# A change to a kernel

A Trainium2 kernel in Tile. Each change is traced through the code before it is run; then its result is given, and at the end why.

## The inputs

From the reference program:

~~~python
D_MODEL = 1024
BATCH = 1
SEQ = 512
DEPTH = 1
GRID_W = 64
CTX_LEN = 256
N_MIXERS = 2
EPS = 1e-6
GLA_HEADS = 4
GLA_KDIM = D_MODEL // 2
GLA_VDIM = D_MODEL
GLA_KHEAD = GLA_KDIM // GLA_HEADS
GLA_VHEAD = GLA_VDIM // GLA_HEADS
GLA_GATE_RANK = 16
GLA_GATE_NORM = 16.0
GLA_CHUNK = 64
POOL_WINDOWS = (2, 4, 8, 16)
POOL_GROUP = D_MODEL // len(POOL_WINDOWS)
N_EXPERTS = 16
N_EXPERT_GROUPS = 4
EXPERTS_PER_GROUP = N_EXPERTS // N_EXPERT_GROUPS
TOP_K = 2
D_EXPERT = D_MODEL // 2
kernel_name = 'hybrid_gla_pool_moe_prefix_dit'
_drawn_inputs = setup_inputs
def setup_inputs(seed: int = 0) -> dict:
    key = jax.random.key(seed)
    ks = jax.random.split(key, 24)
    n_gla = len(range(0, DEPTH, N_MIXERS))
    n_pool = len(range(1, DEPTH, N_MIXERS))
    f32 = jnp.float32
    def nrm(k, shape, fan):
        return jax.random.normal(k, shape, f32) * (fan ** -0.5)
    def rnd(k, shape, s):
        return jax.random.normal(k, shape, f32) * s
    return {
        'x': rnd(ks[0], (BATCH, SEQ, D_MODEL), 1.0),
        'c': rnd(ks[1], (BATCH, D_MODEL), 1.0),
        'ctx': rnd(ks[2], (BATCH, CTX_LEN, D_MODEL), 1.0),
        'c_ctx': rnd(ks[3], (D_MODEL,), 1.0),
        'norm1_g': 1.0 + rnd(ks[4], (DEPTH, D_MODEL), 0.02),
        'norm2_g': 1.0 + rnd(ks[5], (DEPTH, D_MODEL), 0.02),
        'w_mod': 0.5 * nrm(ks[6], (DEPTH, D_MODEL, 6 * D_MODEL), D_MODEL),
        'b_mod': rnd(ks[7], (DEPTH, 6 * D_MODEL), 0.02),
        'gla_w_in': nrm(ks[8], (n_gla, D_MODEL, 2 * GLA_KDIM + 2 * GLA_VDIM), D_MODEL),
        'gla_w_gate_a': nrm(ks[9], (n_gla, 2, D_MODEL, GLA_GATE_RANK), D_MODEL),
        'gla_w_gate_b': nrm(ks[10], (n_gla, 2, GLA_GATE_RANK, GLA_KDIM), GLA_GATE_RANK),
        'gla_b_gate': rnd(ks[11], (n_gla, 2, GLA_KDIM), 0.1),
        'gla_norm_g': 1.0 + rnd(ks[12], (n_gla, GLA_VHEAD), 0.02),
        'gla_w_out': nrm(ks[13], (n_gla, GLA_VDIM, D_MODEL), GLA_VDIM),
        'pool_w': nrm(ks[14], (n_pool, len(POOL_WINDOWS), POOL_GROUP, POOL_GROUP), POOL_GROUP),
        'pool_b': rnd(ks[15], (n_pool, len(POOL_WINDOWS), POOL_GROUP), 0.02),
        'pool_scale': 1.0 + rnd(ks[16], (n_pool, D_MODEL), 0.1),
        'w_router': nrm(ks[17], (D_MODEL, N_EXPERTS), D_MODEL),
        'b_router': rnd(ks[18], (N_EXPERTS,), 0.01),
        'w_gate_e': nrm(ks[19], (DEPTH, N_EXPERTS, D_MODEL, D_EXPERT), D_MODEL),
        'w_up_e': nrm(ks[20], (DEPTH, N_EXPERTS, D_MODEL, D_EXPERT), D_MODEL),
        'w_down_e': nrm(ks[21], (DEPTH, N_EXPERTS, D_EXPERT, D_MODEL), D_EXPERT),
        'final_g': 1.0 + rnd(ks[22], (D_MODEL,), 0.02),
    }
def setup_inputs(seed=0):
    import zlib
    import numpy as np
    out = dict(_drawn_inputs(seed))
    spreads = {}
    factors = {'c_ctx': 2.894,
     'norm1_g': 3.648,
     'gla_b_gate': 3.54,
     'gla_norm_g': 18.005,
     'final_g': 7.833,
     'norm2_g': 8.0,
     'b_router': 6.634}
    for name, (base, spread) in spreads.items():
        noise = np.random.default_rng([zlib.crc32(name.encode()), seed]).standard_normal(out[name].shape)
        drawn = base * np.exp(spread * noise) if base else spread * noise
        out[name] = jnp.asarray(drawn.astype(out[name].dtype))
    for name, factor in factors.items():
        out[name] = (out[name] * factor).astype(out[name].dtype)
    return out
~~~

## The kernel

This version passes the check below. Parts that the changes do not touch are left out, as marked.

~~~python
from contextlib import ExitStack
import concourse.bass as bass
import concourse.tile as tile
from concourse import mybir
from concourse._compat import with_exitstack
from concourse.masks import make_identity
F32 = mybir.dt.float32
F32R = mybir.dt.float32r
BF16 = mybir.dt.bfloat16
I32 = mybir.dt.int32
U8 = mybir.dt.uint8
AF = mybir.ActivationFunctionType
OP = mybir.AluOpType
AX = mybir.AxisListType
PSUM = bass.MemoryType.PSUM
P = 128
D = 1024
T = 512
TC = 256
NT = T // P
H = 4
EPS = 1e-6
GN = 1.0 / 16.0
QS = 128.0 ** -0.5
NE = 16
DE = 512
@with_exitstack
def dit_kernel(ctx: ExitStack, tc: tile.TileContext, I, out):
    nc = tc.nc
    V, S, G, PE = nc.vector, nc.scalar, nc.gpsimd, nc.tensor
    pool = lambda **k: ctx.enter_context(tc.tile_pool(**k))
    cst = pool(name="cst", bufs=1)
    rs = pool(name="rs", bufs=3)
    cv = pool(name="cv", bufs=3)
    stg = pool(name="stg", bufs=2)
    htl = pool(name="htl", bufs=1, side="right")
    pa = pool(name="pa", bufs=6, space=PSUM)
    pb = pool(name="pb", bufs=2, space=PSUM)
    dram = pool(name="dram", bufs=1, space=bass.MemoryType.DRAM)
    def bank(p=None):
        p = p or pa
        return p.tile([P, 512], F32, tag="bk", name="bk")
    def mm3(o, ah, al, bh, bl, first, last):
        PE.matmul(o, ah, bh, start=first, stop=False)
        PE.matmul(o, ah, bl, start=False, stop=False)
        PE.matmul(o, al, bh, start=False, stop=last)
    def split(hi, lo, full, eng=None):
        S.copy(hi, full)
        (eng or V).tensor_sub(lo, full, hi.bitcast(F32))
    S.preload_act_table_set("natural_log_exp_and_others")
    glctx = ExitStack()
    hctx = ExitStack()
    gl = glctx.enter_context(tc.tile_pool(name="gl", bufs=1))
    htc_pool = hctx.enter_context(tc.tile_pool(name="htc", bufs=1, side="right"))
    unit = lambda n, w=2048, dt=F32: gl.tile([P, w], dt, name=n)
    glt = lambda n, shape, dt=F32: gl.tile([P] + shape, dt, name=n)
    A = [unit(f"A{k}") for k in range(3)]
    B = [unit("B0", 4096), cst.tile([P, 2048], F32, name="B1")]
    C = [unit(f"C{k}", 3088) for k in range(2)]
# ... lines 60 to 65 left out
    raw = gl.tile([32, P], F32, name="raw")
# ... lines 67 to 69 left out
    ident = cst.tile([P, P], F32, name="ident")
# ... lines 71 to 78 left out
    def load_mod(ch):
        for s in range(2):
            t = wmb[(2 * ch + s) % 6].rearrange("p (k n) -> p k n", k=8)
            nc.sync.dma_start(t, wm[:, :, s * 1024 + ch * 256:s * 1024 + ch * 256 + 256])
            wmA.append(t)
        if ch % 2 == 0:
            wk.append(stg.tile([P, 4, 512], F32, tag="st", name="st"))
        nc.sync.dma_start(wk[-1][:, 2 * (ch % 2):2 * (ch % 2) + 2], win[:, 2 * ch:2 * ch + 2, 512:1024])
# ... lines 87 to 99 left out
    def polish(y, v, t, n):
        for _ in range(n):
            V.tensor_mul(t, y, y)
            V.scalar_tensor_tensor(t, t, -0.5, v, op0=OP.mult, op1=OP.mult)
            V.scalar_tensor_tensor(y, t, 1.5, y, op0=OP.add, op1=OP.mult)
    def rsqrt(y, ss, n, inv, tag, bias=EPS, act=True):
        v, t = (rs.tile([P, n], F32, tag=tag + x, name="rs" + x) for x in "vt")
        V.tensor_scalar(v, ss, inv, bias, op0=OP.mult, op1=OP.add)
        if act:
            l = rs.tile([P, n], F32, tag=tag + "l", name="rsl")
# ... lines 110 to 112 left out
        else:
            h = rs.tile([P, n], I32, tag=tag + "h", name="rsh")
# ... lines 115 to 117 left out
    xT = [B[1].rearrange("p (k t) -> p k t", k=8), B[0].rearrange("p (k t) -> p k t", k=8)]
    rstd1 = glt("rstd1", [6])
    ss1 = glt("ss1", [6])
    hhl, hll = (htl.tile([P, 8, T], F32R, name=n) for n in ("hhl", "hll"))
    junk = hll[:, 0:2].rearrange("p k t -> p (k t)")
    jk = glt("jk", [256], BF16)
    for u in range(3):
        for n in range(2):
            S.activation(junk, xu[u][:, n], AF.Square, accum_out=ss1[:, 2 * u + n:2 * u + n + 1])
        rsqrt(rstd1[:, 2 * u:2 * u + 2], ss1[:, 2 * u:2 * u + 2], 2, 1.0 / D, "a")
        for n in range(2):
            V.tensor_scalar(xu[u][:, n], xu[u][:, n], rstd1[:, 2 * u + n:2 * u + n + 1], None, op0=OP.mult)
        for k2 in range(4):
            pt = bank()
            ptv = pt.rearrange("p (k t) -> p k t", k=2)
            for k in range(2):
                for n in range(2):
                    kt = 2 * k2 + k
                    PE.transpose(ptv[:, k, n * P:(n + 1) * P], xu[u][:, n, kt * P:(kt + 1) * P], ident)
            dst = xT[0][:, 2 * k2:2 * k2 + 2] if u == 0 else xT[1][:, 2 * k2:2 * k2 + 2, (u - 1) * 256:u * 256]
            (S.copy if k2 % 2 else V.tensor_copy)(dst, ptv)
    vecs = glt("vecs", [26])
    pg = bank(pb)
    PE.transpose(pg[:, 0:26], raw[0:26, :], ident[0:26, 0:26])
    V.tensor_copy(vecs, pg[:, 0:26])
    V.tensor_scalar(vecs[:, 8:16], vecs[:, 8:16], 1.0, None, op0=OP.add)
    ng = glt("ng", [2])
    V.tensor_scalar(ng, vecs[:, 24:26], 0.5, None, op0=OP.mult)
    sh1, a1 = glt("sh1", [8, 2]), glt("a1", [8, 2])
    hhc, hlc = (htc_pool.tile([P, 8, TC], F32R, name=n) for n in ("hhc", "hlc"))
    mp = glt("mp", [2, P])
    for ch in range(4):
        pm = bank(pb)
        for kt in range(8):
# ... lines 152 to 158 left out
        pt = bank(pb)
        PE.transpose(pt[:, 0:P], mp[:, ch % 2], ident)
        pv = pt[:, 0:P].rearrange("p (s j v) -> p s j v", s=2, j=2)
        ks = slice(2 * ch, 2 * ch + 2)
        vb = lambda o: vecs[:, o + 2 * ch:o + 2 * ch + 2].unsqueeze(2).to_broadcast([P, 2, 2])
        V.tensor_add(sh1[:, ks], pv[:, 0, :, 0:2], vb(0))
        V.tensor_add(a1[:, ks], pv[:, 1, :, 0:2], vb(8))
        V.tensor_mul(a1[:, ks], a1[:, ks], vb(16))
        for kt in range(2 * ch, 2 * ch + 2):
            for v, (hh, hl) in enumerate(((hhl, hll), (hhc, hlc))):
                f = xT[1 - v][:, kt]
                V.tensor_scalar(f, f, a1[:, kt, v:v + 1], sh1[:, kt, v:v + 1], op0=OP.mult, op1=OP.add)
                split(hh[:, kt], hl[:, kt], f)
    mrd = dram.tile([8, 512], F32, name="mrd")
    h2d = dram.tile([T, D], F32, name="h2d")
    accd = dram.tile([T + P, D], F32, name="accd")
    mrow = glt("mrow", [512])
    m2 = [0, None]
    def mod2(stage):
        h_, kt = divmod(m2[0], 8)
# ... lines 179 to 186 left out
        st = stage if stage is not None else stg.tile([P, 4, 512], F32, tag="st", name="st")
# ... lines 188 to 196 left out
    def adv(b):
        while b > 0 and bg:
            c = next(bg[0], None)
            if c is None:
                bg.pop(0)
            else:
                b -= c
    def load_w(src, k0):
        t = stg.tile([P, 4, 512], F32, tag="st", name="st")
        nc.sync.dma_start(t, src[:, k0:k0 + 4])
        return t
    def conv(st, k, eng=None):
        wh = cv.tile([P, 2, 512], F32R, tag="wh", name="wh")
        wl = cv.tile([P, 2, 512], F32R, tag="wl", name="wl")
        split(wh, wl, st[:, k:k + 2], eng)
        return wh, wl
    def proj(col, lat_w, ctx_t, lat_t, sts=None, budget=0.0, mods=()):
        nl = 4 if (lat_w or lat_t) else 0
        ps = [bank() for _ in range(nl + (2 if ctx_t else 0))]
        for u in range(2):
            st = sts[u] if sts else load_w(win[:, :, col:col + 512], 4 * u)
            for k2 in range(2):
                wh, wl = conv(st, 2 * k2)
                for k in range(2):
                    kt = 4 * u + 2 * k2 + k
                    for n in range(nl):
                        if lat_w:
                            mm3(ps[n], wh[:, k, n * P:(n + 1) * P], wl[:, k, n * P:(n + 1) * P],
                                hhl[:, kt], hll[:, kt], kt == 0, kt == 7)
                        else:
                            mm3(ps[n], hhl[:, kt, n * P:(n + 1) * P], hll[:, kt, n * P:(n + 1) * P],
                                wh[:, k], wl[:, k], kt == 0, kt == 7)
                    for n in range(2 if ctx_t else 0):
                        mm3(ps[nl + n], hhc[:, kt, n * P:(n + 1) * P], hlc[:, kt, n * P:(n + 1) * P],
                            wh[:, k], wl[:, k], kt == 0, kt == 7)
                adv(budget)
                for m in mods[2 * (2 * u + k2):2 * (2 * u + k2) + 2]:
                    mod2(m)
        return ps
    kT = A[0].rearrange("p (h t) -> p h t", h=4)
    kc = A[1][:, 0:1024].rearrange("p (n d) -> p n d", n=2)
    qT = A[2].rearrange("p (h t) -> p h t", h=4)
    ps = proj(512, True, True, False, sts=wk)
# ... lines 240 to 252 left out
        for k2 in range(4):
# ... lines 254 to 260 left out
    GF = C[0][:, 0:3072].rearrange("p (h t) -> p h t", h=4)
    GB = C[1].rearrange("p (h t) -> p h t", h=4)
# ... lines 263 to 265 left out
    slot = [0]
    def gate(ps, dst, sh):
        tmp = gtmp[:, slot[0] % 4]
        slot[0] += 1
        if sh is not None:
            tmp = tmp.rearrange("p (a n) -> p a n", a=sh)
        S.activation(tmp, ps, AF.Abs)
        S.activation(tmp, tmp, AF.Exp, scale=-1.0)
        S.activation(tmp, tmp, AF.Ln, bias=1.0)
        V.scalar_tensor_tensor(dst, ps, 0.0, tmp, op0=OP.min, op1=OP.subtract)
# ... lines 276 to 295 left out
    def scans():
        V.tensor_copy(tot[:, 1], GB[:, :, 256:769:128])
        for h in range(H):
            V.tensor_tensor_scan(GF[:, h], smask, GF[:, h], 0.0, op0=OP.mult, op1=OP.add)
            V.tensor_tensor_scan(GB[:, h, 0:768], GB[:, h, 0:768], smask, 0.0, op0=OP.add, op1=OP.mult)
            yield 2.1
        V.tensor_copy(tot[:, 0], GF[:, :, 255:768:128])
        V.tensor_add(tot[:, 1], tot[:, 1], GB[:, :, 255:768:128])
        S.activation(dec, tot, AF.Exp, scale=GN)
# ... lines 305 to 308 left out
    ps = proj(0, True, False, False, budget=4.8, mods=[m2s[j % 3] for j in range(8)])
# ... lines 310 to 314 left out
    def ctx_keys():
        V.tensor_scalar(tot16, tot[:, 0, :, 0], GN, None, op0=OP.mult)
        for h in range(H):
            S.activation(ec[:, 0, h], GF[:, h, 0:TC], AF.Exp, scale=-GN, bias=tot16[:, h:h + 1])
        S.activation(ec[:, 1], GB[:, :, 0:TC], AF.Exp, scale=GN)
        for z in range(2):
            for n in range(2):
                pt = bank(pb)
                for h in range(H):
                    PE.transpose(pt[:, h * P:(h + 1) * P], ec[:, z, h, n * P:(n + 1) * P], ident)
                V.tensor_mul(kcd[:, z, n], pt, kc[:, n])
                yield 0.6
# ... lines 327 to 338 left out
    def lvl_ps(Kt, Qt, off, w):
        ps = bank(pb)
        pv = ps[:, 0:8 * w].rearrange("p (a c i) -> p a c i", a=2, c=4)
        for a in range(2):
            for c in range(4):
                for q4 in range(4):
                    j0 = c * P + 32 * q4
                    i0 = c * P + (off(q4))
                    PE.matmul(pv[32 * q4:32 * q4 + 32, a, c], Kt[:, a, j0:j0 + 32], Qt[:, a, i0:i0 + w],
                              start=True, stop=True, tile_position=(0, 32 * q4))
        return pv
    def levels():
# ... lines 351 to 355 left out
        for l in range(6, -1, -1):
            m = 1 << l
            nb = 256 // m
            for hp in range(2):
# ... lines 360 to 362 left out
                Q, K = blk(w[:, 0]), blk(w[:, 1])
# ... lines 364 to 395 left out
        ps = proj(1024 + half * 512, False, True, True, budget=6.0)
# ... lines 397 to 403 left out
    srg = srp.tile([P, 4, 1024], F32, name="srg")
    half = lambda t, k: t[:, k * 1024:(k + 1) * 1024].rearrange("p (h e) -> p h e", h=4)
    SF = [half(A[1], 0), half(A[0], 0), half(A[0], 1), half(A[2], 0)]
    SB = [half(F0, 1), half(F0, 0), half(A[2], 1), half(A[1], 1)]
    for z, st in ((0, SF[0]), (1, SB[3])):
# ... lines 409 to 457 left out
        ps = proj(2048 + half_ * 512, False, False, True, budget=5.5, mods=() if half_ else [None, sh_] * 4)
# ... lines 459 to 465 left out
    wou = [load_w(wo[:, :, 0:512], 4 * u) for u in range(2)]
    wou.append(B[1].rearrange("p (k n) -> p k n", k=4))
    nc.sync.dma_start(wou[2], wo[:, 0:4, 512:1024])
    for c in range(4):
        og = srg[:, c]
        ss = rs.tile([P, 4], F32, tag="oss", name="oss")
        rr = rs.tile([P, 4], F32, tag="orr", name="orr")
        pss = []
        for hp in range(2):
            ps = bank().rearrange("p (a e) -> p a e", a=2)
            pss.append(ps)
            for a in range(2):
                h = 2 * hp + a
                tk = slice(c * P, (c + 1) * P)
                PE.matmul(ps[:, a], Sa[:, h, c], vl[:, c, h * 256:(h + 1) * 256], start=True, stop=False)
                PE.matmul(ps[:, a], Qf[:, h, tk], SF[c][:, h], start=False, stop=False)
                PE.matmul(ps[:, a], Qb[:, h, tk], SB[c][:, h], start=False, stop=True)
            for a in range(2):
                S.activation(jk, ps[:, a], AF.Square, accum_out=ss[:, 2 * hp + a:2 * hp + a + 1])
# ... lines 485 to 488 left out
        for k4 in range(2):
            pt = bank(pb).rearrange("p (k t) -> p k t", k=4)
            for k in range(4):
                PE.transpose(pt[:, k], og[:, (4 * k4 + k) * P:(4 * k4 + k + 1) * P], ident)
            for k in range(2):
                sel = slice(4 * k4 + k, 4 * k4 + k + 3, 2)
                hi = hhl[:, sel, c * P:(c + 1) * P]
                lo = hll[:, sel, c * P:(c + 1) * P]
                src = pt[:, k:k + 3:2]
                S.activation(hi, src, AF.Identity, scale=ng[:, k:k + 1])
                V.scalar_tensor_tensor(lo, src, ng[:, k:k + 1], hi.bitcast(F32), op0=OP.mult, op1=OP.subtract)
    glctx.close()
    rt = pool(name="rt", bufs=1, reuse_waits="tile")
    mo = pool(name="mo", bufs=2, reuse_waits="tile")
    sm = pool(name="sm", bufs=1, reuse_waits="tile")
    su = [sm.tile([P, 2048], F32, name="su%d" % k) for k in range(7)]
    R = lambda n, shape, dt=F32: rt.tile([P] + shape, dt, name=n)
    NX, NY = 3, 2
    g1b = R("g1b", [D])
    xgb = [mo.tile([P, D], F32, tag="xg", name="xg", bufs=NX) for _ in range(NX)]
    sh2b, a2b = xgb[1:3]
    x1T = [None] * 4
    xrb = [su[3][:, k * 512:k * 512 + 512] for k in range(4)]
    rowb = lambda k: mrd[2 * k:2 * k + 2, :].rearrange("(o a) n -> o (a n)", o=1).partition_broadcast(P)
    raw2 = rt.tile([24, P], F32, name="raw2")
    nc.scalar.dma_start(raw2[0:16, :], mrd[2:6, :].rearrange("a (k p) -> (a k) p", p=P))
# ... lines 515 to 519 left out
    n2b = mo.tile([P, D], F32, tag="t4", name="n2b", bufs=NY)
# ... lines 521 to 524 left out
    nc.scalar.dma_start(brb, I["b_router"].rearrange("(o e) -> o e", o=1).partition_broadcast(P))
    G.memset(xgb[0], 0.0)
    nc.scalar.dma_start(accd[T:T + P, :], xgb[0])
    m2T, wra, lb = R("m2T", [24]), R("wra", [8, NE]), R("lb", [NE])
    pg = bank(pb)
    PE.transpose(pg[:, 0:24], raw2, ident[0:24, 0:24])
    V.tensor_copy(m2T, pg[:, 0:24])
    V.scalar_tensor_tensor(m2T[:, 8:16], m2T[:, 8:16], 1.0, m2T[:, 16:24], op0=OP.add, op1=OP.mult)
    V.tensor_mul(wra, wr, m2T[:, 8:16].unsqueeze(2).to_broadcast([P, 8, NE]))
    pg = bank(pb)
    for kt in range(8):
        PE.matmul(pg[:, 0:NE], m2T[:, kt:kt + 1].to_broadcast([P, P]), wr[:, kt], start=kt == 0, stop=kt == 7)
    V.tensor_copy(lb, pg[:, 0:NE])
    srgf = srg.rearrange("p n d -> p (n d)")
    free = su[0:3] + [su[6], None, None, B[1], su[4], su[5], su[3]] + [srgf[:, 0:2048], srgf[:, 2048:4096]]
    QD = 3
    dmas = []
    PART = {"a": (0, 1), "b": (2, 3), "d": (4, 5)}
    wts = [{} for _ in range(NE)]
    def load_part(u, e, part):
        for s in PART[part]:
            t = free.pop(0)
            if t is None:
                t = stg.tile([P, 2048], F32, tag="st", name="st")
            if s < 4:
                w, kk, v = I[("w_gate_e", "w_up_e")[s % 2]], 4, s // 2
            else:
                w, kk, v = I["w_down_e"], 2, s - 4
            w = w[0, e] if isinstance(e, int) else w[0, bass.ds(e, 1)].rearrange("a k n -> (a k) n")
            d = nc.sync.dma_start(t.rearrange("p (k n) -> p k n", k=kk), w.rearrange("(k p) n -> p k n", p=P)[:, kk * v:kk * v + kk])
            if QD and len(dmas) >= QD and not isinstance(e, int):
                tc.add_manual_dep(d.ins, dmas[-QD].ins.name, mybir.DependencyInfo(mybir.DependencyClass.Sync, mybir.DependencyReason.DATA), reason="queue depth")
            dmas.append(d)
            u[s] = t
    def release(u, part):
        free.extend(u.pop(s) for s in PART[part])
    x1 = srg
    ss2 = R("ss2", [4, 3])
    rstd2 = R("rstd2", [4])
    lg, lg0 = R("lg", [4, NE]), R("lg0", [4, NE])
    plg = pb.tile([P, 2, 4, NE], F32, tag="bk", name="plg")
    def oproj(ps, n, w, k, kt):
        mm3(ps, hhl[:, kt, n * P:(n + 1) * P], hll[:, kt, n * P:(n + 1) * P], w[0][:, k], w[1][:, k], kt == 0, kt == 7)
    def x1part(ps, n, hf, eng):
        sl = slice(hf * 512, hf * 512 + 512)
        xr = xrb[n]
        nc.sync.dma_start(xr, I["x"][0, n * P:(n + 1) * P, sl])
        V.tensor_mul(x1[:, n, sl], ps, g1b[:, sl])
        eng.tensor_add(x1[:, n, sl], x1[:, n, sl], xr)
        S.activation(mo.tile([P, 512], BF16, tag="ohx", name="jk2", bufs=4), x1[:, n, sl], AF.Square, accum_out=ss2[:, n, hf:hf + 1])
    def turn(n, hf):
        pt = bank().rearrange("p (k t) -> p k t", k=4)
        for k in range(4):
            kt = 4 * hf + k
            PE.transpose(pt[:, k], x1[:, n, kt * P:(kt + 1) * P], ident)
        x1T[n] = mo.tile([P, DE], F32, tag="he", name="he", bufs=3).rearrange("p (k t) -> p k t", k=4)
        S.copy(x1T[n], pt)
    def logits(n, hf):
        for k in range(4):
            PE.matmul(plg[:, hf, n], x1T[n][:, k], wra[:, 4 * hf + k], start=k == 0, stop=k == 3)
    def second(n):
        x1part(ps[n], n, 1, V)
        nc.sync.dma_start(accd[n * P:(n + 1) * P, :], x1[:, n])
        rsqrt(rstd2[:, n:n + 1], ss2[:, n, 1:2], 1, 1.0 / D, "x", bias=ss2[:, n, 2:3])
    def score(n):
        V.tensor_add(lg[:, n], lg0[:, n], plg[:, 1, n])
        V.scalar_tensor_tensor(lg[:, n], lg[:, n], rstd2[:, n:n + 1], lb, op0=OP.mult, op1=OP.add)
        S.activation(sc[:, n], lg[:, n], AF.Exp, scale=-1.0)
        V.tensor_scalar(sc[:, n], sc[:, n], 1.0, None, op0=OP.add)
        V.reciprocal(sc[:, n], sc[:, n])
        V.tensor_add(sel[:, n], sc[:, n], brb)
    def norm2(n):
        h2 = mo.tile([P, D], F32, tag="t4", name="h2", bufs=NY)
        if n == 3:
            S.mul(h2, x1[:, n], rstd2[:, n:n + 1])
            G.tensor_mul(h2, h2, a2b)
            G.tensor_add(h2, h2, sh2b)
        else:
            for k4 in range(2):
                sl = slice(k4 * 512, k4 * 512 + 512)
                V.scalar_tensor_tensor(h2[:, sl], x1[:, n, sl], rstd2[:, n:n + 1], a2b[:, sl], op0=OP.mult, op1=OP.mult)
            G.tensor_add(h2, h2, sh2b)
        nc.sync.dma_start(h2d[n * P:(n + 1) * P, :], h2)
    sc, sel = R("sc", [4, NE]), R("sel", [4, NE])
    ps = [bank() for _ in range(4)]
    first = [conv(wou[0], 2 * k) for k in range(2)]
    wou.append(load_w(wo[:, :, 512:1024], 4))
    load_part(wts[0], 0, "a")
    load_part(wts[0], 0, "b")
    for k2 in range(4):
        w = first[k2] if k2 < 2 else conv(wou[k2 // 2], 2 * (k2 % 2))
        for k in range(2):
            for n in range(4):
                oproj(ps[n], n, w, k, 2 * k2 + k)
    load_part(wts[1], 1, "a")
    for n in range(4):
        x1part(ps[n], n, 0, G)
    ps = [bank() for _ in range(4)]
    V.tensor_scalar(ss2[:, :, 2:3], ss2[:, :, 0:1], 1.0 / D, EPS, op0=OP.mult, op1=OP.add)
    w = [conv(wou[2], 0), conv(wou[2], 2)]
    load_part(wts[0], 0, "d")
    for g in range(8):
        if g < 4:
            for n in range(4):
                oproj(ps[n], n, w[g // 2], g % 2, g)
            if g == 1:
                w += [conv(wou[3], 0), conv(wou[3], 2)]
        else:
            n = g - 4
            for kt in range(4, 8):
# ... lines 635 to 660 left out
    NS = 2
    ND = NE - NS
    CAPS = [128] * NS + [192] * 2 + [128] * 6 + [64] * 6
# ... lines 664 to 693 left out
    big1, big2 = mo.tile([P, D], F32, tag="t4", name="big1", bufs=NY), R("big2", [512])
# ... lines 695 to 725 left out
    kk = R("kk", [2, 4, 4])
# ... lines 727 to 755 left out
    tiles, cols = [], {}
# ... lines 757 to 762 left out
    NTL = len(tiles)
    gix, gix2, gsl = R("gix", [NTL], I32), R("gix2", [NTL], I32), R("gsl", [NTL])
    pis, ixf = R("pis", [NTL, 7]), R("ixf", [NTL])
    def index_of(c0, tiles, pos, vals, eng=V, two=False):
# ... lines 767 to 771 left out
        for j, (e, o, w) in enumerate(tiles):
            h = mo.tile([P, 4, P], BF16, tag="ohx", name="ohx", bufs=4)
# ... lines 774 to 830 left out
    V.scalar_tensor_tensor(zp, rv[:, :, NS:NE, 8], -1024.0, zk, op0=OP.mult, op1=OP.add)
    ctx2.close()
    g2b = g1b
    nc.scalar.dma_start(g2b, rowb(3))
    fh, fl = hhl.rearrange("p k t -> p (k t)"), hll.rearrange("p k t -> p (k t)")
    slots = [0, 0]
    h2v = h2d.rearrange("r (a n) -> (r a) n", a=2)
    accv = accd.rearrange("r (a n) -> (r a) n", a=2)
    def gather(xg, src, idx, n):
        G.indirect_dma_start(out=xg, out_offset=None, in_=src, in_offset=bass.IndirectOffsetOnAxis(ap=idx, axis=0),
                             bounds_check=n - 1, oob_is_err=False)
    def scatter_add(dst, idx, y, n):
        G.indirect_dma_start(out=dst, out_offset=bass.IndirectOffsetOnAxis(ap=idx, axis=0), in_=y, in_offset=None,
                             bounds_check=n - 1, oob_is_err=True, compute_op=OP.add)
    def areas():
        k = slots[0]
        slots[0] += 1
        return xgb[k % NX], [f[:, (k % 3) * 1024:(k % 3) * 1024 + 1024] for f in (fh, fl)]
    def heareas():
        k = slots[1]
        slots[1] += 1
        return [f[:, 3072 + (k % 2) * 512:3584 + (k % 2) * 512] for f in (fh, fl)]
    class Tile_:
        def __init__(s, c):
            s.idx, s.gs = gix[:, c:c + 1], gsl[:, c:c + 1]
            xg, v = areas()
            gather(xg, h2d[:, :], s.idx, T)
            s.xg, s.v = xg, v
        def xT(s):
            xg, v = s.xg, s.v
            s.xh, s.xl = [f.rearrange("p (k t) -> p k t", k=8) for f in v]
            for k4 in range(2):
                pt = bank().rearrange("p (k t) -> p k t", k=4)
                for k in range(4):
                    kt = 4 * k4 + k
                    PE.transpose(pt[:, k], xg[:, kt * P:(kt + 1) * P], ident)
                sl = slice(4 * k4, 4 * k4 + 4)
                split(s.xh[:, sl], s.xl[:, sl], pt)
            s.pg, s.pu = bank(), bank()
        def gu(s, kt, k, gw, uw):
            for o, (wh, wl) in ((s.pg, gw), (s.pu, uw)):
                mm3(o, s.xh[:, kt], s.xl[:, kt], wh[:, k], wl[:, k], kt == 0, kt == 7)
        def act(s):
            s.he = mo.tile([P, DE], F32, tag="he", name="he", bufs=3)
            S.activation(s.he, s.pg, AF.Silu)
            V.tensor_mul(s.he, s.he, s.pu)
        def tr(s):
            s.hh, s.hl = [f.rearrange("p (k t) -> p k t", k=4) for f in heareas()]
            pt = bank(pb).rearrange("p (k t) -> p k t", k=4)
            for k in range(4):
                PE.transpose(pt[:, k], s.he[:, k * P:(k + 1) * P], ident)
            split(s.hh, s.hl, pt)
            s.py = [bank(), bank()]
        def dn(s, kt, w):
            for a in range(2):
                mm3(s.py[a], s.hh[:, kt], s.hl[:, kt], w[0][:, a], w[1][:, a], kt == 0, kt == 3)
        def store(s):
            s.y = y = mo.tile([P, D], F32, tag="t4", name="y", bufs=NY)
            for a in range(2):
                sl = slice(a * 512, a * 512 + 512)
                s.mark = V.scalar_tensor_tensor(y[:, sl], s.py[a], s.gs, g2b[:, sl], op0=OP.mult, op1=OP.mult)
        def scatter(s):
            scatter_add(accd[:, :], s.idx, s.y, T + P)
    class Half:
        def __init__(s, c):
            s.idx, s.gs = gix2[:, c:c + 1], gsl[:, c:c + 1]
            xg, v = areas()
            gather(xg[:, 0:512], h2v, s.idx, 2 * T)
            s.xg, s.v = xg, v
        def xT(s):
            pt = bank()
            for k in range(4):
                PE.transpose(pt[:, k * P:(k + 1) * P], s.xg[:, k * P:(k + 1) * P], ident)
            xr = s.xg[:, 512:1024]
            V.tensor_copy(xr, pt)
            s.xr = xr.rearrange("p (k a t) -> p k a t", k=4, a=2)
            s.p = bank()
        def pair(s, o, l, r, first, last):
            for a in range(2):
                PE.matmul(o[64 * a:64 * a + 64], l, r[a], start=first, stop=last, tile_position=(0, 64 * a))
        def gu(s, kt, k, gw, uw):
            s.pair(s.p, s.xr[:, kt % 4, kt // 4], (gw[:, k], uw[:, k]), kt == 0, kt == 7)
        def act(s):
            s.he = mo.tile([P, DE], F32, tag="he", name="he", bufs=3)
            S.copy(s.he, s.p)
        def tr(s):
            pt = bank(pb)
            for k in range(4):
                PE.transpose(pt[:, k * P:(k + 1) * P], s.he[:, k * P:(k + 1) * P], ident)
            pt = pt.rearrange("p (k a t) -> p k a t", k=4, a=2)
            s.hr = s.he[:, 0:256].rearrange("p (k t) -> p k t", k=4)
            S.activation(s.hr, pt[:, :, 0], AF.Silu)
            V.tensor_mul(s.hr, s.hr, pt[:, :, 1])
            s.py = bank()
        def dn(s, kt, w):
            s.pair(s.py, s.hr[:, kt], (w[:, 0], w[:, 1]), kt == 0, kt == 3)
        def store(s):
            s.y = y = mo.tile([P, D], F32, tag="t4", name="y", bufs=NY)[:, 0:512]
            for a in range(2):
                q = slice(64 * a, 64 * a + 64)
                s.mark = V.scalar_tensor_tensor(y[q], s.py[q], s.gs[q], g2b[q, a * 512:a * 512 + 512], op0=OP.mult, op1=OP.mult)
        def scatter(s):
            scatter_add(accv, s.idx, s.y, 2 * (T + P))
    class Expert:
        def __init__(s, tls):
            s.raw, s.turned = all(w < P for _, w in tls), False
            s.tls = [(Tile_ if w == P else Half)(c) for c, w in tls]
        def up(s, u, part):
            raw = s.raw
            if part == "a":
                for t in s.tls:
                    t.xT()
            g_, u_ = [u[x].rearrange("p (k n) -> p k n", k=4) for x in PART[part]]
            for k2 in range(2):
                if not raw:
                    gw, uw = conv(g_, 2 * k2), conv(u_, 2 * k2)
                for k in range(2):
                    for t in s.tls:
                        w = (2 * k2 + k, g_, u_) if isinstance(t, Half) else (k, gw, uw)
                        t.gu(4 * (part == "b") + 2 * k2 + k, *w)
            if part == "b":
                for t in s.tls:
                    t.act()
            release(u, part)
        def turn(s):
            if not s.turned:
                for t in s.tls:
                    t.tr()
            s.turned = True
        def down(s, u):
            s.turn()
            for kt in range(4):
                w = u[4 + kt // 2].rearrange("p (k a n) -> p k a n", k=2, a=2)[:, kt % 2]
                if not s.raw:
                    ws = [cv.tile([P, 2, 512], F32R, tag=n, name=n) for n in ("wh", "wl")]
                    split(ws[0], ws[1], w)
                for t in s.tls:
                    t.dn(kt, w if isinstance(t, Half) else ws)
            for t in s.tls:
                t.store()
            s.mark = s.tls[-1].mark
            release(u, "d")
        def scatter(s):
            for t in s.tls:
                t.scatter()
    queue = []
    for i in range(2, NE):
        queue += [(i, "a"), (i - 1, "d"), (i, "b")] if i > 2 else [(i, "a"), (i, "b")]
    queue.append((NE - 1, "d"))
    regs = {}
    def pump():
        while queue and len(free) > 1:
            i, part = queue.pop(0)
            if i not in regs:
                p_ = order[i] - NS
                regs[i] = nc.values_load(eid[0:1, p_:p_ + 1], engines=[nc.sync.engine], min_val=0, max_val=NE - 1)
            load_part(wts[i], regs[i], part)
    def index_for(g):
        c0 = cols[order[g[0]]][0][0]
        c1 = cols[order[g[-1]]][-1][0] + 1
        index_of(c0, tiles[c0:c1], lambda e: zp[:, :, e - NS], vals)
    ss3, rstd3 = R("ss3", [4]), R("rstd3", [4])
    fin = {}
    def finish_load():
        if not fin:
            fin["y"] = [f[:, h * 1024:h * 1024 + 1024] for f in (free.pop(0), free.pop(0)) for h in range(2)]
            f = free.pop(0)
            fin["g"], fin["j"] = f[:, 0:1024], f[:, 1024:2048]
            fin["h"] = free.pop(0)[:, 0:512]
            fg = I["final_g"].rearrange("(o n) -> o n", o=1)
            nc.scalar.dma_start(fin["g"], fg.partition_broadcast(P))
            for a in range(2):
                nc.scalar.dma_start(fin["h"][64 * a:64 * a + 64, :], fg[:, a * 512:a * 512 + 512].partition_broadcast(64))
        for t in range(4):
            nc.sync.dma_start(fin["y"][t], accd[t * P:(t + 1) * P, :])
    def finish():
        for t in range(4):
            S.activation(fin["j"], fin["y"][t], AF.Square, accum_out=ss3[:, t:t + 1])
        rsqrt(rstd3, ss3, 4, 1.0 / D, "o", act=False)
        for t in range(4):
            y = fin["y"][t]
            if t == 3:
                S.mul(y, y, rstd3[:, t:t + 1])
                G.tensor_mul(y, y, fin["g"])
            else:
                V.scalar_tensor_tensor(y, y, rstd3[:, t:t + 1], fin["g"], op0=OP.mult, op1=OP.mult)
            nc.sync.dma_start(out[0, t * P:(t + 1) * P, :], y)
    outv = out[0].rearrange("r (a n) -> (r a) n", a=2)
    SELP = R("SELP", [2, 64])
    V.tensor_add(SELP, ident[:, 0:64].unsqueeze(1).to_broadcast([P, 2, 64]), ident[:, 64:128].unsqueeze(1).to_broadcast([P, 2, 64]))
    lss, lrs = R("lss", [2]), R("lrs", [2])
    lz = []
    def late_rows(t):
        t.z = areas()[0][:, 0:512]
        gather(t.z, accv, t.idx, 2 * T)
    def late_add(t):
        k = len(lz)
        V.tensor_add(t.z, t.z, t.y)
        S.activation(mo.tile([P, 512], BF16, tag="ohx", name="jk3", bufs=4), t.z, AF.Square, accum_out=lss[:, k:k + 1])
        lz.append(t.z)
    def late_out():
        pt = bank(pb)
        PE.matmul(pt[:, 0:2], SELP.rearrange("p a b -> p (a b)"), lss, start=True, stop=True)
        rsqrt(lrs, pt[:, 0:2], 2, 1.0 / D, "a", act=False)
        for k in range(2):
            V.scalar_tensor_tensor(lz[k], lz[k], lrs[:, k:k + 1], fin["h"], op0=OP.mult, op1=OP.mult)
    def late_store(t):
        G.indirect_dma_start(out=outv, out_offset=bass.IndirectOffsetOnAxis(ap=t.idx, axis=0), in_=t.z, in_offset=None,
                             bounds_check=2 * T - 1, oob_is_err=False)
    with tc.manual_schedule(engines={G.engine}):
        ex = [Expert(cols[order[k]]) for k in range(2)]
        for i in range(NE - 1):
            ex[i].up(wts[i], "a")
            pump()
            while i and len(ex) < min(NE, i + 3):
                ex.append(Expert(cols[order[len(ex)]]))
            if i:
                ex[i - 1].down(wts[i - 1])
                pump()
            ex[i].up(wts[i], "b")
            pump()
            if i == 0:
                index_for(range(2, 4))
            elif i % 2 and i + 3 < NE:
                index_for(range(i + 3, min(i + 5, NE)))
            if i:
                ex[i - 1].scatter()
        finish_load()
    with tc.manual_schedule(engines={G.engine, V.engine, S.engine, PE.engine}):
        p_, q_ = ex[NE - 2:]
        q_.up(wts[NE - 1], "a")
        late_rows(p_.tls[0])
        p_.down(wts[NE - 2])
        q_.up(wts[NE - 1], "b")
        p_.scatter()
        late_rows(q_.tls[0])
# ... lines 1067 to 1077 left out
    NB = 8
# ... lines 1079 to 1121 left out
        for part in "abd":
# ... lines 1123 to 1130 left out
_INS = ["x", "c", "ctx", "c_ctx", "norm1_g", "norm2_g", "w_mod", "b_mod", "gla_w_in", "gla_w_gate_a",
        "gla_w_gate_b", "gla_b_gate", "gla_norm_g", "gla_w_out", "w_router", "b_router", "w_gate_e",
        "w_up_e", "w_down_e", "final_g"]
def kernel(**inputs):
# ... lines 1135 to 1138 left out
    arrays, ins = {}, {}
    for name in _INS:
        a = _np.ascontiguousarray(inputs[name])
        arrays[f"in_{name}_dram"] = a
        ins[name] = nc.dram_tensor(f"in_{name}_dram", a.shape, mybir.dt.from_np(a.dtype), kind="ExternalInput").ap()
    out = nc.dram_tensor("out_0_dram", (1, T, D), F32, kind="ExternalOutput").ap()
# ... lines 1145 to 1149 left out
~~~

## The check

Each version is built for the chip and then run in the instruction-level simulator with its race detector on. The run must end, and the outputs must be finite and agree with the reference within bounds. A version can fail by a data race, a semaphore race, a deadlock, NaN or inf, wrong values, a read of memory that it has not written, or a refusal by the build. The simulator fills memory that was never written with NaN and refuses most reads of bytes that still belong to an earlier tile. Tile gives a tile its slot at its first write; tiles of one tag take their slots in the order in which the code first writes them, while other ready work may be reordered; a deadlock over slots is found when the kernel is built.

## Change 1, to the kernel above

~~~diff
--- before.py
+++ after.py
@@ -31,7 +31,6 @@
     pool = lambda **k: ctx.enter_context(tc.tile_pool(**k))
     cst = pool(name="cst", bufs=1)
     rs = pool(name="rs", bufs=3)
-    cv = pool(name="cv", bufs=3)
     stg = pool(name="stg", bufs=2)
     htl = pool(name="htl", bufs=1, side="right")
     pa = pool(name="pa", bufs=6, space=PSUM)
@@ -118,8 +117,11 @@
     xT = [B[1].rearrange("p (k t) -> p k t", k=8), B[0].rearrange("p (k t) -> p k t", k=8)]
     rstd1 = glt("rstd1", [6])
     ss1 = glt("ss1", [6])
-    hhl, hll = (htl.tile([P, 8, T], F32R, name=n) for n in ("hhl", "hll"))
-    junk = hll[:, 0:2].rearrange("p k t -> p (k t)")
+    fh, fl = (htl.tile([P, 6, T], F32R, name=n) for n in ("fh", "fl"))
+    fx = htl.tile([P, 2, 2, T], F32R, name="fx")
+    HK = (0, 1, 2, 3, 4, 6)
+    hhl, hll = ([f[:, HK.index(kt)] if kt in HK else fx[:, i, kt // 2 - 2] for kt in range(8)] for i, f in enumerate((fh, fl)))
+    junk = fl[:, 0:2].rearrange("p k t -> p (k t)")
     jk = glt("jk", [256], BF16)
     for u in range(3):
         for n in range(2):
@@ -144,7 +146,7 @@
     ng = glt("ng", [2])
     V.tensor_scalar(ng, vecs[:, 24:26], 0.5, None, op0=OP.mult)
     sh1, a1 = glt("sh1", [8, 2]), glt("a1", [8, 2])
-    hhc, hlc = (htc_pool.tile([P, 8, TC], F32R, name=n) for n in ("hhc", "hlc"))
+    hhc, hlc = ([f[:, kt] for kt in range(8)] for f in (htc_pool.tile([P, 8, TC], F32R, name=n) for n in ("hhc", "hlc")))
     mp = glt("mp", [2, P])
     for ch in range(4):
         pm = bank(pb)
@@ -168,7 +170,7 @@
             for v, (hh, hl) in enumerate(((hhl, hll), (hhc, hlc))):
                 f = xT[1 - v][:, kt]
                 V.tensor_scalar(f, f, a1[:, kt, v:v + 1], sh1[:, kt, v:v + 1], op0=OP.mult, op1=OP.add)
-                split(hh[:, kt], hl[:, kt], f)
+                split(hh[kt], hl[kt], f)
     mrd = dram.tile([8, 512], F32, name="mrd")
     h2d = dram.tile([T, D], F32, name="h2d")
     accd = dram.tile([T + P, D], F32, name="accd")
@@ -205,29 +207,30 @@
         t = stg.tile([P, 4, 512], F32, tag="st", name="st")
         nc.sync.dma_start(t, src[:, k0:k0 + 4])
         return t
-    def conv(st, k, eng=None):
-        wh = cv.tile([P, 2, 512], F32R, tag="wh", name="wh")
-        wl = cv.tile([P, 2, 512], F32R, tag="wl", name="wl")
-        split(wh, wl, st[:, k:k + 2], eng)
-        return wh, wl
+    cvs = [[cst.tile([P, 2, 512], F32R, name=n + str(k)) for n in ("wh", "wl")] for k in range(2)]
+    def conv(st):
+        w = cvs.pop(0)
+        cvs.append(w)
+        split(w[0], w[1], st)
+        return w
     def proj(col, lat_w, ctx_t, lat_t, sts=None, budget=0.0, mods=()):
         nl = 4 if (lat_w or lat_t) else 0
         ps = [bank() for _ in range(nl + (2 if ctx_t else 0))]
         for u in range(2):
             st = sts[u] if sts else load_w(win[:, :, col:col + 512], 4 * u)
             for k2 in range(2):
-                wh, wl = conv(st, 2 * k2)
+                wh, wl = conv(st[:, 2 * k2:2 * k2 + 2])
                 for k in range(2):
                     kt = 4 * u + 2 * k2 + k
                     for n in range(nl):
                         if lat_w:
                             mm3(ps[n], wh[:, k, n * P:(n + 1) * P], wl[:, k, n * P:(n + 1) * P],
-                                hhl[:, kt], hll[:, kt], kt == 0, kt == 7)
+                                hhl[kt], hll[kt], kt == 0, kt == 7)
                         else:
-                            mm3(ps[n], hhl[:, kt, n * P:(n + 1) * P], hll[:, kt, n * P:(n + 1) * P],
+                            mm3(ps[n], hhl[kt][:, n * P:(n + 1) * P], hll[kt][:, n * P:(n + 1) * P],
                                 wh[:, k], wl[:, k], kt == 0, kt == 7)
                     for n in range(2 if ctx_t else 0):
-                        mm3(ps[nl + n], hhc[:, kt, n * P:(n + 1) * P], hlc[:, kt, n * P:(n + 1) * P],
+                        mm3(ps[nl + n], hhc[kt][:, n * P:(n + 1) * P], hlc[kt][:, n * P:(n + 1) * P],
                             wh[:, k], wl[:, k], kt == 0, kt == 7)
                 adv(budget)
                 for m in mods[2 * (2 * u + k2):2 * (2 * u + k2) + 2]:
@@ -491,9 +494,8 @@
             for k in range(4):
                 PE.transpose(pt[:, k], og[:, (4 * k4 + k) * P:(4 * k4 + k + 1) * P], ident)
             for k in range(2):
-                sel = slice(4 * k4 + k, 4 * k4 + k + 3, 2)
-                hi = hhl[:, sel, c * P:(c + 1) * P]
-                lo = hll[:, sel, c * P:(c + 1) * P]
+                tk = slice(c * P, (c + 1) * P)
+                hi, lo = [f[:, 4:6, tk] if k4 > k else fx[:, i, :, tk] if k4 else f[:, k:k + 3:2, tk] for i, f in enumerate((fh, fl))]
                 src = pt[:, k:k + 3:2]
                 S.activation(hi, src, AF.Identity, scale=ng[:, k:k + 1])
                 V.scalar_tensor_tensor(lo, src, ng[:, k:k + 1], hi.bitcast(F32), op0=OP.mult, op1=OP.subtract)
@@ -501,7 +503,7 @@
     rt = pool(name="rt", bufs=1, reuse_waits="tile")
     mo = pool(name="mo", bufs=2, reuse_waits="tile")
     sm = pool(name="sm", bufs=1, reuse_waits="tile")
-    su = [sm.tile([P, 2048], F32, name="su%d" % k) for k in range(7)]
+    su = [sm.tile([P, 2048], F32, name="su%d" % k) for k in range(8)]
     R = lambda n, shape, dt=F32: rt.tile([P] + shape, dt, name=n)
     NX, NY = 3, 2
     g1b = R("g1b", [D])
@@ -536,35 +538,38 @@
         PE.matmul(pg[:, 0:NE], m2T[:, kt:kt + 1].to_broadcast([P, P]), wr[:, kt], start=kt == 0, stop=kt == 7)
     V.tensor_copy(lb, pg[:, 0:NE])
     srgf = srg.rearrange("p n d -> p (n d)")
-    free = su[0:3] + [su[6], None, None, B[1], su[4], su[5], su[3]] + [srgf[:, 0:2048], srgf[:, 2048:4096]]
+    free = su[0:3] + [su[6], None, None, B[1], su[4], su[5], su[3]] + [su[7], srgf[:, 0:2048], srgf[:, 2048:4096]]
     QD = 3
     dmas = []
     PART = {"a": (0, 1), "b": (2, 3), "d": (4, 5)}
     wts = [{} for _ in range(NE)]
+    def load_unit(u, e, s):
+        t = free.pop(0)
+        if t is None:
+            t = stg.tile([P, 2048], F32, tag="st", name="st")
+        if s < 4:
+            w, kk, v = I[("w_gate_e", "w_up_e")[s % 2]], 4, s // 2
+        else:
+            w, kk, v = I["w_down_e"], 2, s - 4
+        w = w[0, e] if isinstance(e, int) else w[0, bass.ds(e, 1)].rearrange("a k n -> (a k) n")
+        d = nc.sync.dma_start(t.rearrange("p (k n) -> p k n", k=kk), w.rearrange("(k p) n -> p k n", p=P)[:, kk * v:kk * v + kk])
+        if QD and len(dmas) >= QD and not isinstance(e, int):
+            tc.add_manual_dep(d.ins, dmas[-QD].ins.name, mybir.DependencyInfo(mybir.DependencyClass.Sync, mybir.DependencyReason.DATA), reason="queue depth")
+        dmas.append(d)
+        u[s] = t
     def load_part(u, e, part):
         for s in PART[part]:
-            t = free.pop(0)
-            if t is None:
-                t = stg.tile([P, 2048], F32, tag="st", name="st")
-            if s < 4:
-                w, kk, v = I[("w_gate_e", "w_up_e")[s % 2]], 4, s // 2
-            else:
-                w, kk, v = I["w_down_e"], 2, s - 4
-            w = w[0, e] if isinstance(e, int) else w[0, bass.ds(e, 1)].rearrange("a k n -> (a k) n")
-            d = nc.sync.dma_start(t.rearrange("p (k n) -> p k n", k=kk), w.rearrange("(k p) n -> p k n", p=P)[:, kk * v:kk * v + kk])
-            if QD and len(dmas) >= QD and not isinstance(e, int):
-                tc.add_manual_dep(d.ins, dmas[-QD].ins.name, mybir.DependencyInfo(mybir.DependencyClass.Sync, mybir.DependencyReason.DATA), reason="queue depth")
-            dmas.append(d)
-            u[s] = t
-    def release(u, part):
-        free.extend(u.pop(s) for s in PART[part])
+            load_unit(u, e, s)
+    def release(u, *us):
+        free.extend(u.pop(s) for s in us)
+        pump()
     x1 = srg
     ss2 = R("ss2", [4, 3])
     rstd2 = R("rstd2", [4])
     lg, lg0 = R("lg", [4, NE]), R("lg0", [4, NE])
     plg = pb.tile([P, 2, 4, NE], F32, tag="bk", name="plg")
     def oproj(ps, n, w, k, kt):
-        mm3(ps, hhl[:, kt, n * P:(n + 1) * P], hll[:, kt, n * P:(n + 1) * P], w[0][:, k], w[1][:, k], kt == 0, kt == 7)
+        mm3(ps, hhl[kt][:, n * P:(n + 1) * P], hll[kt][:, n * P:(n + 1) * P], w[0][:, k], w[1][:, k], kt == 0, kt == 7)
     def x1part(ps, n, hf, eng):
         sl = slice(hf * 512, hf * 512 + 512)
         xr = xrb[n]
@@ -607,12 +612,13 @@
         nc.sync.dma_start(h2d[n * P:(n + 1) * P, :], h2)
     sc, sel = R("sc", [4, NE]), R("sel", [4, NE])
     ps = [bank() for _ in range(4)]
-    first = [conv(wou[0], 2 * k) for k in range(2)]
+    wconv = lambda kt: conv(wou[kt // 4][:, kt % 4:kt % 4 + 2])
+    first = [wconv(0), wconv(2)]
     wou.append(load_w(wo[:, :, 512:1024], 4))
     load_part(wts[0], 0, "a")
     load_part(wts[0], 0, "b")
     for k2 in range(4):
-        w = first[k2] if k2 < 2 else conv(wou[k2 // 2], 2 * (k2 % 2))
+        w = first[k2] if k2 < 2 else wconv(2 * k2)
         for k in range(2):
             for n in range(4):
                 oproj(ps[n], n, w, k, 2 * k2 + k)
@@ -621,14 +627,14 @@
         x1part(ps[n], n, 0, G)
     ps = [bank() for _ in range(4)]
     V.tensor_scalar(ss2[:, :, 2:3], ss2[:, :, 0:1], 1.0 / D, EPS, op0=OP.mult, op1=OP.add)
-    w = [conv(wou[2], 0), conv(wou[2], 2)]
+    w = [wconv(8), wconv(10)]
     load_part(wts[0], 0, "d")
     for g in range(8):
         if g < 4:
             for n in range(4):
                 oproj(ps[n], n, w[g // 2], g % 2, g)
-            if g == 1:
-                w += [conv(wou[3], 0), conv(wou[3], 2)]
+            if g % 2:
+                w.append(wconv(11 + g))
         else:
             n = g - 4
             for kt in range(4, 8):
@@ -831,9 +837,10 @@
     V.scalar_tensor_tensor(zp, rv[:, :, NS:NE, 8], -1024.0, zk, op0=OP.mult, op1=OP.add)
     ctx2.close()
     g2b = g1b
+    cvs.append([fx[:, 0], fx[:, 1]])
     nc.scalar.dma_start(g2b, rowb(3))
-    fh, fl = hhl.rearrange("p k t -> p (k t)"), hll.rearrange("p k t -> p (k t)")
-    slots = [0, 0]
+    fh, fl = (f.rearrange("p k t -> p (k t)") for f in (fh, fl))
+    slots = [0, 0, 0]
     h2v = h2d.rearrange("r (a n) -> (r a) n", a=2)
     accv = accd.rearrange("r (a n) -> (r a) n", a=2)
     def gather(xg, src, idx, n):
@@ -842,28 +849,29 @@
     def scatter_add(dst, idx, y, n):
         G.indirect_dma_start(out=dst, out_offset=bass.IndirectOffsetOnAxis(ap=idx, axis=0), in_=y, in_offset=None,
                              bounds_check=n - 1, oob_is_err=True, compute_op=OP.add)
+    def xbuf():
+        slots[2] += 1
+        return xgb[(slots[2] - 1) % NX]
     def areas():
         k = slots[0]
         slots[0] += 1
-        return xgb[k % NX], [f[:, (k % 3) * 1024:(k % 3) * 1024 + 1024] for f in (fh, fl)]
+        return [f[:, (k % 2) * 1024:(k % 2) * 1024 + 1024] for f in (fh, fl)]
     def heareas():
         k = slots[1]
         slots[1] += 1
-        return [f[:, 3072 + (k % 2) * 512:3584 + (k % 2) * 512] for f in (fh, fl)]
+        return [f[:, 2048 + (k % 2) * 512:2560 + (k % 2) * 512] for f in (fh, fl)]
     class Tile_:
         def __init__(s, c):
             s.idx, s.gs = gix[:, c:c + 1], gsl[:, c:c + 1]
-            xg, v = areas()
-            gather(xg, h2d[:, :], s.idx, T)
-            s.xg, s.v = xg, v
+            s.xg = xbuf()
+            gather(s.xg, h2d[:, :], s.idx, T)
         def xT(s):
-            xg, v = s.xg, s.v
-            s.xh, s.xl = [f.rearrange("p (k t) -> p k t", k=8) for f in v]
+            s.xh, s.xl = [f.rearrange("p (k t) -> p k t", k=8) for f in areas()]
             for k4 in range(2):
                 pt = bank().rearrange("p (k t) -> p k t", k=4)
                 for k in range(4):
                     kt = 4 * k4 + k
-                    PE.transpose(pt[:, k], xg[:, kt * P:(kt + 1) * P], ident)
+                    PE.transpose(pt[:, k], s.xg[:, kt * P:(kt + 1) * P], ident)
                 sl = slice(4 * k4, 4 * k4 + 4)
                 split(s.xh[:, sl], s.xl[:, sl], pt)
             s.pg, s.pu = bank(), bank()
@@ -894,9 +902,8 @@
     class Half:
         def __init__(s, c):
             s.idx, s.gs = gix2[:, c:c + 1], gsl[:, c:c + 1]
-            xg, v = areas()
-            gather(xg[:, 0:512], h2v, s.idx, 2 * T)
-            s.xg, s.v = xg, v
+            s.xg = xbuf()
+            gather(s.xg[:, 0:512], h2v, s.idx, 2 * T)
         def xT(s):
             pt = bank()
             for k in range(4):
@@ -936,14 +943,13 @@
             s.raw, s.turned = all(w < P for _, w in tls), False
             s.tls = [(Tile_ if w == P else Half)(c) for c, w in tls]
         def up(s, u, part):
-            raw = s.raw
             if part == "a":
                 for t in s.tls:
                     t.xT()
             g_, u_ = [u[x].rearrange("p (k n) -> p k n", k=4) for x in PART[part]]
             for k2 in range(2):
-                if not raw:
-                    gw, uw = conv(g_, 2 * k2), conv(u_, 2 * k2)
+                if not s.raw:
+                    gw, uw = [conv(f[:, 2 * k2:2 * k2 + 2]) for f in (g_, u_)]
                 for k in range(2):
                     for t in s.tls:
                         w = (2 * k2 + k, g_, u_) if isinstance(t, Half) else (k, gw, uw)
@@ -951,7 +957,7 @@
             if part == "b":
                 for t in s.tls:
                     t.act()
-            release(u, part)
+            release(u, *PART[part])
         def turn(s):
             if not s.turned:
                 for t in s.tls:
@@ -962,29 +968,30 @@
             for kt in range(4):
                 w = u[4 + kt // 2].rearrange("p (k a n) -> p k a n", k=2, a=2)[:, kt % 2]
                 if not s.raw:
-                    ws = [cv.tile([P, 2, 512], F32R, tag=n, name=n) for n in ("wh", "wl")]
-                    split(ws[0], ws[1], w)
+                    ws = conv(w)
                 for t in s.tls:
                     t.dn(kt, w if isinstance(t, Half) else ws)
+                if kt % 2:
+                    release(u, 4 + kt // 2)
             for t in s.tls:
                 t.store()
             s.mark = s.tls[-1].mark
-            release(u, "d")
         def scatter(s):
             for t in s.tls:
                 t.scatter()
     queue = []
     for i in range(2, NE):
-        queue += [(i, "a"), (i - 1, "d"), (i, "b")] if i > 2 else [(i, "a"), (i, "b")]
-    queue.append((NE - 1, "d"))
+        for j, part in [(i, "a"), (i - 1, "d"), (i, "b")] if i > 2 else [(i, "a"), (i, "b")]:
+            queue += [(j, s) for s in PART[part]]
+    queue += [(NE - 1, s) for s in PART["d"]]
     regs = {}
     def pump():
-        while queue and len(free) > 1:
-            i, part = queue.pop(0)
+        while queue and free:
+            i, s = queue.pop(0)
             if i not in regs:
                 p_ = order[i] - NS
                 regs[i] = nc.values_load(eid[0:1, p_:p_ + 1], engines=[nc.sync.engine], min_val=0, max_val=NE - 1)
-            load_part(wts[i], regs[i], part)
+            load_unit(wts[i], regs[i], s)
     def index_for(g):
         c0 = cols[order[g[0]]][0][0]
         c1 = cols[order[g[-1]]][-1][0] + 1
@@ -1021,7 +1028,7 @@
     lss, lrs = R("lss", [2]), R("lrs", [2])
     lz = []
     def late_rows(t):
-        t.z = areas()[0][:, 0:512]
+        t.z = xbuf()[:, 0:512]
         gather(t.z, accv, t.idx, 2 * T)
     def late_add(t):
         k = len(lz)
@@ -1041,14 +1048,11 @@
         ex = [Expert(cols[order[k]]) for k in range(2)]
         for i in range(NE - 1):
             ex[i].up(wts[i], "a")
-            pump()
             while i and len(ex) < min(NE, i + 3):
                 ex.append(Expert(cols[order[len(ex)]]))
             if i:
                 ex[i - 1].down(wts[i - 1])
-                pump()
             ex[i].up(wts[i], "b")
-            pump()
             if i == 0:
                 index_for(range(2, 4))
             elif i % 2 and i + 3 < NE:
~~~

### Trace

1. The hunks, in order.
   - `cv` is dropped (2 tags × 3 slots × 4 KiB).
   - `hhl`/`hll` become lists of views into `fh`, `fl` [P,6,512] and `fx` [P,2,2,512]. `junk` moves to `fl`.
   - `hhc`/`hlc` become lists, and `split` in the modulation loop indexes them.
   - `cvs` holds two weight pairs in `cst`. `conv` takes a view and rotates them.
   - `proj` and `oproj` use the new indexing. The output stage picks `hi, lo` by case.
   - `su` gets an eighth tile, and `free` gets `su[7]`.
   - `load_unit` loads one slot. `release` takes unit numbers and calls `pump`.
   - `wconv` appends in the second output projection at g = 1 and 3.
   - `cvs.append([fx[:, 0], fx[:, 1]])`. `areas` has two slots, `heareas` moves, and `xbuf` rotates `xgb`.
   - `down` releases after kt 1 and 3. The queue holds units, and the explicit `pump()` calls go.

2. Space. `cv` gave 24 KiB and `cst` takes 4 × 4096 = 16384 bytes. `su7` takes 8192 bytes. Late total: −24576 + 16384 + 8192 = 0. The early phase, without `su`, falls by 8192. `htl`: 2 × 12288 + 8192 = 32768, equal to the old 2 × 16384. No growth.

3. View mapping. `HK = (0, 1, 2, 3, 4, 6)`: kt 0..4 go to planes 0..4 and kt 6 to plane 5. kt 5 goes to `fx[:, i, 0]`, kt 7 to `fx[:, i, 1]`. The inner lists are built at unpacking, so `f` and `i` are right for each. All eight kt are written by `split(hh[kt], hl[kt], f)` before the first `proj`.

4. Output-stage cases; the old `sel` was 4*k4+k and 4*k4+k+2.
   - k4=0,k=0: `f[:, 0:3:2]`, kt 0 and 2.
   - k4=0,k=1: planes 1 and 3.
   - k4=1,k=0: `k4 > k`, so `f[:, 4:6]`, which is kt 4 and 6.
   - k4=1,k=1: `fx[:, i, :, tk]`, kt 5 and 7.

   Each is [P,2,128], as `src` is. `tk` gets the value it already had in that loop. Both instructions keep SBUF outputs and a single PSUM tensor input.

5. Does a two-set rotation overwrite a pair still to be read? In `proj` one pair lives per k2 step, and its matmuls are emitted before the same set returns two steps later. In the first output projection `first` holds sets X, Y; k2=2 takes X after k2=0's matmuls, k2=3 takes Y after k2=1's. Then `w = [wconv(8), wconv(10)]` takes X, Y after all of those. At g=1 `wconv(12)` takes X after `w[0]` served g=0 and 1; at g=3 `wconv(14)` takes Y after `w[1]` served g=2 and 3. `11+g` is 12 and 14, giving `wou[3][:, 0:2]` and `[:, 2:4]`; index 3 exists after the append. The old code took both at g=1, which two sets would not allow; the new `if g % 2` prevents that. Rewrites of a long-lived tile are ordered by Tile's tracked dependencies.

6. Does the later read of `wou[3]` make a slot cycle on tag "st"? `wou[3]` takes the slot of `wou[0]`, whose readers are `first`. `load_part(wts[1], 1, "a")` takes two st slots: the first needs `wconv(4)` and `wconv(6)`, the second needs `wconv(12)` and `wconv(14)`. `wconv(14)` now waits for oproj g=2,3, which need `w[1]`, `hhl`, and four pa banks. Those banks need `V.tensor_mul(x1[:, n, sl], ps, g1b[:, sl])` from `x1part`. None of that reads `wts[1]`. The `xr` loads share the sync queue with the waiting weight load, but this region has no manual schedule, so a load without a slot need not be placed ahead of ready ones. The old `conv(wou[3], 2)` likewise waited for matmuls of the same loop, through the slot of `wconv(8)`'s counterpart. The g body is partly left out, so uses of banks there stay unseen. No cycle appears.

7. `cvs.append([fx[:, 0], fx[:, 1]])`: each half is [P,2,512], the shape of every `st` passed. The last readers of `fx` are the kt 5 and 7 output projections, earlier in the code, so the copy into it is a tracked write-after-read. In `up` a k2 step takes two of three sets, and step 2 takes the third and the first, whose matmuls are already emitted. `down` passes `[:, kt % 2]` of a (k a n) view, also [P,2,512].

8. Areas. The flattened `fh` has 3072 columns: 0:1024, 1024:2048, then 2048:2560 and 2560:3072. No overlap with each other or with `fx`. `areas()` is now called only in `Tile_.xT`. The widest expert, 192, has one full tile, so slot k returns two full tiles later, when its gate and up matmuls are already emitted. Reassigning `fh, fl` leaves the `hhl` views intact.

9. `xbuf` counts one per tile and one per `late_rows`, exactly as `slots[0]` did. `xgb` picks are therefore unchanged, the `Half` scratch at `[:, 512:1024]` included.

10. Weight slots: 13 now. Experts 0 and 1 take 12 between them; `wts[1]` parts b and d are loaded in lines left out. In order that gives `su5`, `su3`, then `su7` and half of `srg`; the other half of `srg` stays free. The x1 reads of `srg` precede in code and are tracked.

11. Could a unit be missing when read? Queue: 2a, 2b, 3a, 2d, 3b, 4a, 3d, 4b ... 15b, 15d. Use: 2a, 1d, 2b, 3a, 2d, 3b. After up(0,"a") three are free, so (2,0), (2,1), (2,2) load. up(0,"b") frees two: (2,3), (3,0). By up(2,"a") everything needed is present. A middle trip uses and loads in the same order. After i=14, held are 14d and 15a,b,d, 8 units; 13 − 8 = 5 free with an empty queue, and `finish_load` pops 2 + 1 + 1 = 4. `release` calls `pump` only from `up` and `down`, by which time `pump`, `queue` and `regs` exist.

12. Early release in `down`: unit 4 goes after kt=1's matmuls, unit 5 after kt=3's. Later trips read only `u[5]`. `gu` and `dn` readers, raw `Half` ones too, are emitted before the refill load. The queue-depth dependency points to a load three earlier, whose slot readers also precede, so no backward edge. `values_load` still runs once per expert on sync, with registers used across the same interleaving. In the last manual block the queue is empty, so `pump` emits nothing.

13. Old names: printed `conv`, `release`, `load_part` and `areas` callers match the new signatures. Callers in left-out lines cannot be checked.

14. Forecast. The riskiest access is the second weight pair rewritten during the second output projection; it closes with `if g % 2: w.append(wconv(11 + g))`, placed after the matmuls that read the set. Next is `fx` as third pair, closed by its position after all `oproj` calls. Space is neutral, the maps agree, and the queue counts balance. A pass is expected.

Verdict before the run: it passes the check (chance of passing: 86 in 100).

### Result

The version passed the check.

## Why change 1 passed

A near version deadlocked:

~~~text
DeadlockException: Deadlock detected!
Tile wh_471 (needed by I-517, InstTensorCopy from kernel.py::47) is waiting for a slot of tag 'wh' (without tag= or offset=, a tile's tag is its name) of pool 'cst' (bufs=1); all of that tag's slots are held by wh_469.
Tile st_692 (needed by I-693, InstDMACopy from kernel.py::208) is waiting for a slot of tag 'st' (without tag= or offset=, a tile's tag is its name) of pool 'stg' (bufs=2); all of that tag's slots are held by st_109, st_116.
[cut]
~~~

From that version to this one:

~~~diff
--- before.py
+++ after.py
@@ -208,5 +208,5 @@
         nc.sync.dma_start(t, src[:, k0:k0 + 4])
         return t
-    cvs = [[cst.tile([P, 2, 512], F32R, name=n) for n in ("wh", "wl")] for _ in range(2)]
+    cvs = [[cst.tile([P, 2, 512], F32R, name=n + str(k)) for n in ("wh", "wl")] for k in range(2)]
     def conv(st):
         w = cvs.pop(0)
~~~

The easiest break is in the four long-lived tiles that replace the `cv` ring. A tile without `tag=` or `offset=` takes its name as tag, and `cst` has `bufs=1`, so equal names share one slot; the message states the tag rule. `cst.tile([P, 2, 512], F32R, name=n + str(k))` gives wh0, wl0, wh1 and wl1: four tags, four slots.

The near version used `name=n` for both pairs, the only line that differs. Its second `wh` tile, wh_471, waited for the slot held by wh_469. `conv` pops a pair and appends it again, so the first pair has later writers and readers down to the expert loop. Its slot frees only after all of them, and in `proj` the first pair's later matmuls accumulate into the same `ps` banks after the matmuls that read the second pair: a cycle. The st_692 line is likely a consequence. Its slots are held by st_109 and st_116, probably the `wk` stages, whose remaining conversion cannot run.

With distinct slots, only rewrites of the same pair need ordering. Each is emitted after the matmuls that read it, in the second output projection through `if g % 2:` and `w.append(wconv(11 + g))`.

On a chip. No chip run of this version is shown, and a pass in the simulator leaves that open.

The trace in hindsight. The forecast was right. Recounted: net growth 0 bytes, 13 weight slots, 5 free after the last loop trip against 4 popped. Steps 3 to 5, 7, 8, 11 and 12 decided the pass: view map, set rotation, areas, unit queue, early release. One real risk went untested: step 1 says "`cvs` holds two weight pairs in `cst`", and step 2 counts four tiles' bytes, but no step checks that the four names give four slots at `bufs=1`, which is where the near version deadlocked. Steps 6 and 7 rested partly on the left-out part of the g body, step 8 on the left-out tile list, step 13 on unseen callers; the pass settles these for the checker.

To carry over. When a rotating pool is replaced by a hand-rotated list of tiles from a `bufs=1` pool, check that every tile alive at once has its own slot, by its own tag, the name included, or by `bufs=` on the tile, before checking the rotation.
